# Output projection to FFN router: prompt sum of squares folded on VectorE, and the prompt modulation on ScalarE rescheduled

A Trainium2 kernel in raw Bass, reviewed for correctness before it was run.

## The reference

~~~python
import math
import jax, jax.numpy as jnp
from jax import lax
import numpy as np
D_MODEL = 1024
BATCH = 1
SEQ = 256
DEPTH = 1
DEC_BATCH = 8
DEC_SEQ = 8
PAST_LEN = 1024
PAGE_SIZE = 128
HEAD_DIM = 64
N_FOX_HEADS = 8
N_MOBA_HEADS = 8
FOX_WIDTH = N_FOX_HEADS * HEAD_DIM
MOBA_WIDTH = N_MOBA_HEADS * HEAD_DIM
IN_WIDTH = 3 * FOX_WIDTH + N_FOX_HEADS + 3 * MOBA_WIDTH
FOX_QBLOCK = 128
MOBA_BLOCK = 256
MOBA_TOPK = 3
MOBA_QCHUNK = 16
T5_BUCKETS = 32
T5_MAX_DIST = 128
N_GROUPS = 4
EXPERTS_PER_GROUP = 8
N_EXPERTS = N_GROUPS * EXPERTS_PER_GROUP
TOPK_IN_GROUP = 2
D_EXPERT = D_MODEL // 4
MOE_ROW_BLOCK = 128
RMS_EPS = 1e-6
kernel_name = 'hymba_fox_moba_hmoe_decode_step'
def rmsnorm(x, g):
    xf = x.astype(jnp.float32)
    y = xf * lax.rsqrt(jnp.mean(xf * xf, axis=-1, keepdims=True) + RMS_EPS)
    return (y * g.astype(jnp.float32)).astype(x.dtype)
def ada_modulation(c, w_ada, b_ada):
    m = jnp.einsum('bd,de->be', jax.nn.silu(c), w_ada) + b_ada
    return jnp.split(m[:, None, :], 6, axis=-1)
def modulate(h, shift, scale):
    return h * (1.0 + scale) + shift
def masked_softmax(s, mask):
    return jax.nn.softmax(jnp.where(mask, s.astype(jnp.float32), -jnp.inf), axis=-1)
def t5_bucket(rel):
    max_exact = T5_BUCKETS // 2
    rel = jnp.maximum(rel, 0)
    relf = jnp.maximum(rel, 1).astype(jnp.float32)
    large = max_exact + (jnp.log(relf / max_exact) / math.log(T5_MAX_DIST / max_exact)
                         * (T5_BUCKETS - max_exact)).astype(jnp.int32)
    large = jnp.minimum(large, T5_BUCKETS - 1)
    return jnp.where(rel < max_exact, rel, large)
def project(h, w_in, b_forget):
    B, S, _ = h.shape
    z = jnp.einsum('bsd,de->bse', h, w_in)
    widths = [FOX_WIDTH] * 3 + [N_FOX_HEADS] + [MOBA_WIDTH] * 3
    cuts = [int(c) for c in np.cumsum(widths)[:-1]]
    fq, fk, fv, fg, mq, mk, mv = jnp.split(z, cuts, axis=-1)
    logf = jax.nn.log_sigmoid(fg.astype(jnp.float32) + b_forget.astype(jnp.float32))
    hf = lambda t: t.reshape(B, S, N_FOX_HEADS, HEAD_DIM)
    hm = lambda t: t.reshape(B, S, N_MOBA_HEADS, HEAD_DIM)
    return hf(fq), hf(fk), hf(fv), logf, hm(mq), hm(mk), hm(mv)
def fox_attend(q, k, v, fq, fk, q_pos, k_pos):
    s = jnp.einsum('bqhd,bthd->bhqt', q, k).astype(jnp.float32) * HEAD_DIM ** -0.5
    s = s + fq[..., :, None] - fk[..., None, :]
    p = masked_softmax(s, k_pos[None, :] <= q_pos[:, None])
    return jnp.einsum('bhqt,bthd->bqhd', p.astype(v.dtype), v)
def fox_prompt(q, k, v, logf):
    B, S, H, Dh = q.shape
    F = jnp.cumsum(logf, axis=1).transpose(0, 2, 1)
    pos = jnp.arange(S, dtype=jnp.int32)
    nqb = S // FOX_QBLOCK
    q_blk = q.reshape(B, nqb, FOX_QBLOCK, H, Dh).transpose(1, 0, 2, 3, 4)
    f_blk = F.reshape(B, H, nqb, FOX_QBLOCK).transpose(2, 0, 1, 3)
    p_blk = pos.reshape(nqb, FOX_QBLOCK)
    out = lax.map(lambda a: fox_attend(a[0], k, v, a[1], F, a[2], pos), (q_blk, f_blk, p_blk))
    return out.transpose(1, 0, 2, 3, 4).reshape(B, S, H * Dh)
def fox_sample(q, k, v, logf, cache_k, cache_v, cache_logf, page_table):
    DB, DS, H, Dh = q.shape
    past_k = cache_k[page_table].reshape(DB, -1, H, Dh)
    past_v = cache_v[page_table].reshape(DB, -1, H, Dh)
    past_l = cache_logf[page_table].reshape(DB, -1, H)
    past_len = past_k.shape[1]
    k_all = jnp.concatenate([past_k, k], axis=1)
    v_all = jnp.concatenate([past_v, v], axis=1)
    F = jnp.cumsum(jnp.concatenate([past_l.astype(jnp.float32), logf], axis=1), axis=1).transpose(0, 2, 1)
    k_pos = jnp.arange(past_len + DS, dtype=jnp.int32)
    q_pos = k_pos[past_len:]
    out = fox_attend(q, k_all, v_all, F[..., past_len:], F, q_pos, k_pos)
    return out.reshape(DB, DS, H * Dh)
def pad_to_blocks(t, n_blocks):
    pad = n_blocks * MOBA_BLOCK - t.shape[1]
    return jnp.pad(t, ((0, 0), (0, pad), (0, 0), (0, 0)))
def block_means(k_pad):
    B, T, H, Dh = k_pad.shape
    kb = k_pad.reshape(B, T // MOBA_BLOCK, MOBA_BLOCK, H, Dh).astype(jnp.float32)
    return kb.mean(axis=2).astype(k_pad.dtype)
def moba_attend(q, q_pos, k_pad, v_pad, k_mean, t5_bias):
    B, Q, H, Dh = q.shape
    NB = k_mean.shape[1]
    n_sel = min(MOBA_TOPK, NB)
    own = (q_pos // MOBA_BLOCK).astype(jnp.int32)
    gate = jnp.einsum('bqhd,bnhd->bhqn', q, k_mean).astype(jnp.float32)
    gate = jnp.where(jnp.arange(NB)[None, :] < own[:, None], gate, -jnp.inf)
    _, sel = lax.top_k(gate, n_sel)
    sel_ok = jnp.arange(n_sel)[None, :] < own[:, None]
    blk = jnp.concatenate([sel.astype(jnp.int32),
                           jnp.broadcast_to(own[:, None], (B, H, Q, 1))], axis=-1)
    blk_ok = jnp.concatenate([jnp.broadcast_to(sel_ok, (B, H, Q, n_sel)),
                              jnp.ones((B, H, Q, 1), dtype=bool)], axis=-1)
    ns = blk.shape[-1]
    kb = k_pad.reshape(B, NB, MOBA_BLOCK, H, Dh)
    vb = v_pad.reshape(B, NB, MOBA_BLOCK, H, Dh)
    bi = jnp.arange(B)[:, None, None, None]
    hi = jnp.arange(H)[None, :, None, None]
    kg = kb[bi, blk, :, hi]
    vg = vb[bi, blk, :, hi]
    key_pos = blk[..., None] * MOBA_BLOCK + jnp.arange(MOBA_BLOCK, dtype=jnp.int32)
    rel = q_pos[:, None, None] - key_pos
    mask = blk_ok[..., None] & (rel >= 0)
    bias = t5_bias.T[hi[..., None], t5_bucket(rel)].astype(jnp.float32)
    s = jnp.einsum('bqhd,bhqnkd->bhqnk', q, kg).astype(jnp.float32) * HEAD_DIM ** -0.5 + bias
    p = masked_softmax(s.reshape(B, H, Q, ns * MOBA_BLOCK), mask.reshape(B, H, Q, ns * MOBA_BLOCK))
    return jnp.einsum('bhqm,bhqmd->bqhd', p.astype(vg.dtype),
                      vg.reshape(B, H, Q, ns * MOBA_BLOCK, Dh))
def moba_prompt(q, k, v, t5_bias):
    B, S, H, Dh = q.shape
    nb = -(-S // MOBA_BLOCK)
    k_pad = pad_to_blocks(k, nb)
    v_pad = pad_to_blocks(v, nb)
    k_mean = block_means(k_pad)
    nqc = S // MOBA_QCHUNK
    q_c = q.reshape(B, nqc, MOBA_QCHUNK, H, Dh).transpose(1, 0, 2, 3, 4)
    p_c = jnp.arange(S, dtype=jnp.int32).reshape(nqc, MOBA_QCHUNK)
    out = lax.map(lambda a: moba_attend(a[0], a[1], k_pad, v_pad, k_mean, t5_bias), (q_c, p_c))
    return out.transpose(1, 0, 2, 3, 4).reshape(B, S, H * Dh)
def moba_sample(q, k, v, cache_k, cache_v, page_table, t5_bias):
    DB, DS, H, Dh = q.shape
    past_k = cache_k[page_table].reshape(DB, -1, H, Dh)
    past_v = cache_v[page_table].reshape(DB, -1, H, Dh)
    past_len = past_k.shape[1]
    nb = -(-(past_len + DS) // MOBA_BLOCK)
    k_pad = pad_to_blocks(jnp.concatenate([past_k, k], axis=1), nb)
    v_pad = pad_to_blocks(jnp.concatenate([past_v, v], axis=1), nb)
    q_pos = past_len + jnp.arange(DS, dtype=jnp.int32)
    out = moba_attend(q, q_pos, k_pad, v_pad, block_means(k_pad), t5_bias)
    return out.reshape(DB, DS, H * Dh)
def merge_groups(o_fox, o_moba, g_fox, g_moba, w_out):
    o = jnp.concatenate([rmsnorm(o_fox, g_fox), rmsnorm(o_moba, g_moba)], axis=-1)
    return jnp.einsum('bse,ed->bsd', o, w_out)
def grouped_expert_mlp(h, expert_id, weight, w1, w3, w2):
    N, D = h.shape
    A = N * TOPK_IN_GROUP
    flat_e = expert_id.reshape(A).astype(jnp.int32)
    flat_tok = jnp.arange(A, dtype=jnp.int32) // TOPK_IN_GROUP
    flat_w = weight.reshape(A)
    order = jnp.argsort(flat_e)
    e_sorted = flat_e[order]
    tok_sorted = flat_tok[order]
    counts = jnp.bincount(flat_e, length=N_EXPERTS)
    start = jnp.cumsum(counts) - counts
    padded = (counts + MOE_ROW_BLOCK - 1) // MOE_ROW_BLOCK * MOE_ROW_BLOCK
    pend = jnp.cumsum(padded)
    pstart = pend - padded
    dest = pstart[e_sorted] + (jnp.arange(A, dtype=jnp.int32) - start[e_sorted])
    n_blocks = -(-(A + N_EXPERTS * (MOE_ROW_BLOCK - 1)) // MOE_ROW_BLOCK)
    rows = jnp.zeros((n_blocks * MOE_ROW_BLOCK, D), h.dtype).at[dest].set(h[tok_sorted])
    block_e = jnp.clip(jnp.searchsorted(pend, jnp.arange(n_blocks) * MOE_ROW_BLOCK, side='right'),
                       0, N_EXPERTS - 1)
    def block_mlp(a):
        xb, e = a
        return (jax.nn.silu(xb @ w1[e]) * (xb @ w3[e])) @ w2[e]
    y = lax.map(block_mlp, (rows.reshape(n_blocks, MOE_ROW_BLOCK, D), block_e)).reshape(-1, D)
    contrib = y[dest] * flat_w[order][:, None].astype(y.dtype)
    return jnp.zeros((N, D), y.dtype).at[tok_sorted].add(contrib)
def hier_moe(h, w_rg, b_rg, w_re, b_re, w1, w3, w2):
    N = h.shape[0]
    hf = h.astype(jnp.float32)
    g_logits = jnp.einsum('nd,dg->ng', hf, w_rg.astype(jnp.float32)) + b_rg.astype(jnp.float32)
    g_prob = jax.nn.softmax(g_logits, axis=-1)
    g_idx = jnp.argmax(g_logits, axis=-1)
    g_w = jnp.take_along_axis(g_prob, g_idx[:, None], axis=-1)
    e_logits = (jnp.einsum('nd,de->ne', hf, w_re.astype(jnp.float32)) + b_re.astype(jnp.float32))
    e_logits = jnp.take_along_axis(e_logits.reshape(N, N_GROUPS, EXPERTS_PER_GROUP),
                                   g_idx[:, None, None], axis=1)[:, 0]
    top_p, top_i = lax.top_k(jax.nn.softmax(e_logits, axis=-1), TOPK_IN_GROUP)
    top_p = top_p / jnp.sum(top_p, axis=-1, keepdims=True)
    expert_id = g_idx[:, None].astype(jnp.int32) * EXPERTS_PER_GROUP + top_i
    return grouped_expert_mlp(h, expert_id, g_w * top_p, w1, w3, w2)
def ffn_sublayer(x, shift, scale, gate, g, w_rg, b_rg, w_re, b_re, w1, w3, w2):
    B, S, D = x.shape
    h = modulate(rmsnorm(x, g), shift, scale)
    y = hier_moe(h.reshape(B * S, D), w_rg, b_rg, w_re, b_re, w1, w3, w2).reshape(B, S, D)
    return x + gate * y
def setup_inputs(seed: int = 0) -> dict:
    key = jax.random.key(seed)
    ks = jax.random.split(key, 32)
    D = D_MODEL
    n_pages = PAST_LEN // PAGE_SIZE
    n_used = DEC_BATCH * n_pages
    n_phys = (5 * n_used + 3) // 4
    nrm = lambda k, shape, s=1.0: s * jax.random.normal(k, shape, jnp.float32)
    page_table = jax.random.permutation(ks[7], n_phys)[:n_used].reshape(DEC_BATCH, n_pages).astype(jnp.int32)
    b_forget = jnp.broadcast_to(jnp.linspace(1.0, 5.0, N_FOX_HEADS), (DEPTH, N_FOX_HEADS)) \
        + nrm(ks[14], (DEPTH, N_FOX_HEADS), 0.1)
    return {
        'x_prompt': nrm(ks[0], (BATCH, SEQ, D)),
        'x_sample': nrm(ks[1], (DEC_BATCH, DEC_SEQ, D)),
        'cache_fox_k': nrm(ks[2], (DEPTH, n_phys, PAGE_SIZE, N_FOX_HEADS, HEAD_DIM)),
        'cache_fox_v': nrm(ks[3], (DEPTH, n_phys, PAGE_SIZE, N_FOX_HEADS, HEAD_DIM)),
        'cache_fox_logf': jax.nn.log_sigmoid(3.0 + nrm(ks[4], (DEPTH, n_phys, PAGE_SIZE, N_FOX_HEADS))),
        'cache_moba_k': nrm(ks[5], (DEPTH, n_phys, PAGE_SIZE, N_MOBA_HEADS, HEAD_DIM)),
        'cache_moba_v': nrm(ks[6], (DEPTH, n_phys, PAGE_SIZE, N_MOBA_HEADS, HEAD_DIM)),
        'page_table': page_table,
        'c_prompt': nrm(ks[8], (BATCH, D)),
        'c_sample': nrm(ks[9], (DEC_BATCH, D)),
        'w_ada': nrm(ks[10], (DEPTH, D, 6 * D), 0.5 * D ** -0.5),
        'b_ada': nrm(ks[11], (DEPTH, 6 * D), 0.02),
        'g_attn': 1.0 + nrm(ks[12], (DEPTH, D), 0.02),
        'w_in': nrm(ks[13], (DEPTH, D, IN_WIDTH), D ** -0.5),
        'b_forget': b_forget,
        'g_out_fox': 1.0 + nrm(ks[15], (DEPTH, FOX_WIDTH), 0.02),
        'g_out_moba': 1.0 + nrm(ks[16], (DEPTH, MOBA_WIDTH), 0.02),
        't5_bias': nrm(ks[17], (T5_BUCKETS, N_MOBA_HEADS), 0.3),
        'w_out': nrm(ks[18], (DEPTH, D, D), D ** -0.5),
        'g_ffn': 1.0 + nrm(ks[19], (DEPTH, D), 0.02),
        'w_router_group': nrm(ks[20], (DEPTH, D, N_GROUPS), D ** -0.5),
        'b_router_group': nrm(ks[21], (DEPTH, N_GROUPS), 0.01),
        'w_router_expert': nrm(ks[22], (DEPTH, D, N_EXPERTS), D ** -0.5),
        'b_router_expert': nrm(ks[23], (DEPTH, N_EXPERTS), 0.01),
        'w1': nrm(ks[24], (DEPTH, N_EXPERTS, D, D_EXPERT), D ** -0.5),
        'w3': nrm(ks[25], (DEPTH, N_EXPERTS, D, D_EXPERT), D ** -0.5),
        'w2': nrm(ks[26], (DEPTH, N_EXPERTS, D_EXPERT, D), D_EXPERT ** -0.5),
        'g_final': 1.0 + nrm(ks[27], (D,), 0.02),
    }
def reference(x_prompt, x_sample, cache_fox_k, cache_fox_v, cache_fox_logf, cache_moba_k, cache_moba_v,
              page_table, c_prompt, c_sample, w_ada, b_ada, g_attn, w_in, b_forget, g_out_fox, g_out_moba,
              t5_bias, w_out, g_ffn, w_router_group, b_router_group, w_router_expert, b_router_expert,
              w1, w3, w2, g_final):
    xp, xs = x_prompt, x_sample
    p_fk, p_fv, p_fl, p_mk, p_mv = [], [], [], [], []
    s_fk, s_fv, s_fl, s_mk, s_mv = [], [], [], [], []
    for l in range(DEPTH):
        mp = ada_modulation(c_prompt, w_ada[l], b_ada[l])
        ms = ada_modulation(c_sample, w_ada[l], b_ada[l])
        hp = modulate(rmsnorm(xp, g_attn[l]), mp[0], mp[1])
        fq, fk, fv, fl, mq, mk, mv = project(hp, w_in[l], b_forget[l])
        o = merge_groups(fox_prompt(fq, fk, fv, fl), moba_prompt(mq, mk, mv, t5_bias),
                         g_out_fox[l], g_out_moba[l], w_out[l])
        xp = xp + mp[2] * o
        p_fk.append(fk); p_fv.append(fv); p_fl.append(fl); p_mk.append(mk); p_mv.append(mv)
        hs = modulate(rmsnorm(xs, g_attn[l]), ms[0], ms[1])
        fq, fk, fv, fl, mq, mk, mv = project(hs, w_in[l], b_forget[l])
        o_fox = fox_sample(fq, fk, fv, fl, cache_fox_k[l], cache_fox_v[l], cache_fox_logf[l], page_table)
        o_moba = moba_sample(mq, mk, mv, cache_moba_k[l], cache_moba_v[l], page_table, t5_bias)
        xs = xs + ms[2] * merge_groups(o_fox, o_moba, g_out_fox[l], g_out_moba[l], w_out[l])
        s_fk.append(fk); s_fv.append(fv); s_fl.append(fl); s_mk.append(mk); s_mv.append(mv)
        xp = ffn_sublayer(xp, mp[3], mp[4], mp[5], g_ffn[l], w_router_group[l], b_router_group[l],
                          w_router_expert[l], b_router_expert[l], w1[l], w3[l], w2[l])
        xs = ffn_sublayer(xs, ms[3], ms[4], ms[5], g_ffn[l], w_router_group[l], b_router_group[l],
                          w_router_expert[l], b_router_expert[l], w1[l], w3[l], w2[l])
    y_prompt = rmsnorm(xp, g_final)
    y_sample = rmsnorm(xs, g_final)
    new_fox_k_prompt = jnp.stack(p_fk)
    new_fox_v_prompt = jnp.stack(p_fv)
    new_fox_logf_prompt = jnp.stack(p_fl)
    new_moba_k_prompt = jnp.stack(p_mk)
    new_moba_v_prompt = jnp.stack(p_mv)
    new_fox_k_sample = jnp.stack(s_fk)
    new_fox_v_sample = jnp.stack(s_fv)
    new_fox_logf_sample = jnp.stack(s_fl)
    new_moba_k_sample = jnp.stack(s_mk)
    new_moba_v_sample = jnp.stack(s_mv)
    return (y_prompt, y_sample, new_fox_k_prompt, new_fox_v_prompt, new_fox_logf_prompt,
            new_moba_k_prompt, new_moba_v_prompt, new_fox_k_sample, new_fox_v_sample,
            new_fox_logf_sample, new_moba_k_sample, new_moba_v_sample)
_drawn_inputs = setup_inputs
def setup_inputs(seed=0):
    import zlib
    import numpy as np
    out = dict(_drawn_inputs(seed))
    spreads = {}
    factors = {'g_attn': 2.99,
     'g_out_fox': 8.0,
     'g_out_moba': 8.0,
     'g_ffn': 4.374,
     'b_router_group': 8.0,
     'b_router_expert': 6.949,
     'g_final': 3.087}
    for name, (base, spread) in spreads.items():
        noise = np.random.default_rng([zlib.crc32(name.encode()), seed]).standard_normal(out[name].shape)
        drawn = base * np.exp(spread * noise) if base else spread * noise
        out[name] = __import__('jax').numpy.asarray(drawn.astype(out[name].dtype))
    for name, factor in factors.items():
        out[name] = (out[name] * factor).astype(out[name].dtype)
    return out
~~~

## The kernel before

This version passed the check below.

Parts that the change does not touch are left out, as marked.

~~~python
from contextlib import ExitStack
import numpy as np
import concourse.bass as bass
from concourse import mybir
F32 = mybir.dt.float32
I32 = mybir.dt.int32
U32 = mybir.dt.uint32
ALU = mybir.AluOpType
ACT = mybir.ActivationFunctionType
AX = mybir.AxisListType
P = 128
D = 1024
KC = D // P
NP = 256
NB = 8
NQ = 8
NS = NB * NQ
NT = NP + NS
TILES = [(0, P), (P, P), (2 * P, NS)]
H = 8
HD = 64
W = H * HD
PC = W // P
PAGES = 8
PAGE = 128
NSEQ = NB + 1
NEG = -1.0e30
EPS = 1e-6
NG, EPG = 4, 8
NE = NG * EPG
DE = 256
FC = DE // P
BLK = 64
ASSIGN = 2 * NT
SORTED = ASSIGN + BLK
MAXOV = (ASSIGN - 1) // BLK
BUCKETS = 32
MOD_SHIFT1, MOD_SCALE1, MOD_GATE1, MOD_SHIFT2, MOD_SCALE2, MOD_GATE2 = range(6)
CONST = {}
_at = 0
for _n, _w in [("ident", P), ("ones", P), ("pick", P), ("pick_own", P), ("causal", 2 * P), ("before", P),
# ... lines 42 to 44 left out
    if _n == "suf_lo":
        NCONST = _at
    CONST[_n] = (_at, _at + _w)
    _at += _w
NEARLY = CONST["back_no"][0] - NCONST
NLATE = P
REV = 256
FWD = 144
WROW = 384 + NQ + FWD
WREP = 32
# ... lines 55 to 96 left out
def trunk_kernel(nc, ins, outs):
# ... lines 98 to 103 left out
    scr_f = nc.dram_tensor("scr_f", (H, NP), F32).ap()
    scr_w = nc.dram_tensor("scr_w", (H, WREP, WROW), F32).ap()
    scr_h = nc.dram_tensor("scr_h", (NT, D), F32).ap()
    scr_g = nc.dram_tensor("scr_g", (NSEQ, D), F32).ap()
    scr_y = nc.dram_tensor("scr_y", (ASSIGN + MAXOV * BLK, D), F32).ap()
    y_halves = scr_y[0:ASSIGN, :].rearrange("r (h n) -> (r h) n", h=2)
    with ExitStack() as ctx:
        def sb(name, shape, dt=F32):
            return ctx.enter_context(nc.sbuf_tensor(name, shape, dt))
        def sem(name):
            return ctx.enter_context(nc.semaphore(name))
        RS = 3
        SLOT = 8 * D
        ES = 4
        ESLOT = 2 * KC * DE + FC * D
# ... lines 119 to 236 left out
        NJ = ASSIGN // P
# ... lines 238 to 245 left out
        A = region(3072, 192).rearrange("p (a t n) -> p a t n", a=2, t=3)
# ... lines 247 to 279 left out
        ps = [ctx.enter_context(nc.psum_tensor(f"ps{i}", [P, 512], F32)) for i in range(8)]
# ... lines 281 to 301 left out
        S = {n: sem(n) for n in names}
        rows_in = [(k_in[0], 32 * NB), (k_in[1], 32 * NB), (v_in[0], 32 * NB), (v_in[1], 32 * NB), (head_in, 64)]
        block = ctx.enter_context(nc.Block())
        HELD = ES + 2
        LOAD_TURNS = (NE - HELD) // HELD
        TURNS = LOAD_TURNS - 1
        FIRST = HELD + 1
        LAST = FIRST + TURNS * HELD
# ... lines 310 to 315 left out
        PROJ = ([(True, 2, j * P, j) for j in range(8)]
                + [(False, 3, 0, (0, t)) for t in range(3)] + [(True, 3, W + j * P, 8 + j) for j in range(4)]
                + [(True, 4, j * P, 12 + j) for j in range(4)] + [(False, 4, W, (1, t)) for t in range(3)])
        SAMPLE_VALUES = (10, 21)
        FIN_TILES = (2, 0, 1)
# ... lines 321 to 330 left out
        TOK_ROUNDS = ([(0, t, hf) for t in range(2) for hf in range(2)]
# ... lines 332 to 336 left out
        ADA_SLOT = [1, 2, 0, 0, 0, 1]
        ADA_FREE = [1, 1, 2, 3, 4, 3]
        ADA_IN = [2, 1, 2, 3, 4, 5]
        WIN_SLOT = {2: 0, 3: 1, 4: 2}
        WIN_IN = {2: 1, 3: 4, 4: 2}
# ... lines 342 to 345 left out
        OUT_ROUNDS = ([(m, 0, NP) for m in range(4)] + [(m, 0, NT) for m in range(4, KC)]
                      + [(m, NP, NT) for m in range(4)])
        OUT_BANK = [4, 5, 6, 7, 2, 3, 4, 5, 6, 7, 2, 3]
        KEY_BANK = [5, 5, 5, 6, 4, 6]
# ... lines 350 to 471 left out
        def _(pool):
# ... lines 473 to 545 left out
            for p in range(2, NB):
                load_keys(p)
                load_values(p)
            pool.wait_ge(S["ssq2"], 2)
            pool.dma_start(back_no, consts[:, NCONST + NEARLY:]).then_inc(small_in, 16)
            pool.wait_ge(S["htok_tp"], 12)
# ... lines 552 to 571 left out
            def store_block(e):
                pool.wait_ge(S["y_ev_a"], e + 1)
                pool.wait_ge(S["y_ev_v"], e + 1)
                pool.indirect_dma_start(y_halves, bass.IndirectOffsetOnAxis(y_row[:, e:e + 1], 0),
                                        y_last if e == NE - 1 else y_st[:, e % 2, :],
                                        None, bounds_check=2 * ASSIGN - 1, oob_is_err=False
                                        ).then_inc(S[f"y_dma{e % 2}"], 16)
# ... lines 579 to 608 left out
        def _(act):
# ... lines 610 to 615 left out
            act.wait_ge(S["head_tp"], 1)
            nc.scalar.activation(c_sig, ps[4][:, 0:KC * NSEQ], ACT.Exp, scale=-1.0).then_inc(S["c_exp"], 1)
            for k in range(0, KC, 2):
                act.wait_ge(S["x_tp"], k + 1)
                nc.scalar.copy(xT[:, k, :], ps[k % 4][:, 0:NT]).then_inc(S["x_ev_a"], 1)
            for k in range(KC):
                act.wait_ge(*((S["x_ev_a"], k // 2 + 1) if k % 2 == 0 else (S["x_ev_v"], k // 2 + 1)))
                if k == 0:
                    act.wait_ge(S["head_ev"], 2)
# ... lines 625 to 635 left out
            def proj_round(r):
                act.wait_ge(S["proj_mm"], r + 1)
                if r == SAMPLE_VALUES[0]:
# ... lines 639 to 641 left out
                    return
                dst, src, scale = proj_evac(r)
                nc.scalar.activation(dst, src, ACT.Copy, scale=scale).then_inc(S["proj_a"], 1)
            def value_rows_out(g):
                vp, vs, done = ((o_fv_p, o_fv_s, S["out_fox"]), (o_mv_p, o_mv_s, S["out_moba"]))[g]
# ... lines 647 to 668 left out
            act.wait_ge(S["fg_v"], 2)
            nc.scalar.activation(ez, az, ACT.Exp, scale=-1.0).then_inc(S["fg_a"], 1)
            proj_round(4)
            act.wait_ge(S["fg_v"], 3)
# ... lines 673 to 707 left out
            def prompt_exp(n):
                act.wait_ge(S["pr_max"], 3 * (n + 1))
                for j in range(2):
                    nc.scalar.activation(pr_p[n % 4][j], pr_p[n % 4][j], ACT.Exp,
                                         bias=pr_m[:, n % 4, j:j + 1], accum_out=pr_l[:, n % 4, j:j + 1]
                                         ).then_inc(S["pr_exp"], 1)
            for p in range(9):
# ... lines 715 to 724 left out
            def pick(p):
                nc.scalar.activation(pick_b[p % 2], const("pick"), ACT.Copy, scale=const("of_seq")[:, p:p + 1])
                nc.scalar.activation(pick_own_b[p % 2], const("pick_own", NS), ACT.Copy,
                                     scale=const("of_seq_own", NS)[:, p:p + 1]).then_inc(S["pick_set"], 1)
            def turned_keys(p, j0, j1):
                for j in range(j0, j1, 2):
# ... lines 731 to 733 left out
            def pair_exp(p):
                act.wait_ge(S["bias_set"], p + 1)
                for n in range(4):
                    q, a = n // 2, n % 2
                    nc.scalar.activation(
                        p_nat[:, 512 * q:512 * q + 512].rearrange("p (t a x) -> p a t x", a=2, t=4)[:, a],
                        ps[q][:, 256 * a:256 * a + 256].rearrange("p (t x) -> p t x", t=4), ACT.Exp,
                        bias=bias5[:, n:n + 1], accum_out=sum5[:, n:n + 1])
                nc.scalar.activation(p_nat[:, D:], ps[2][:, 0:NS], ACT.Exp, bias=bias5[:, 4:5],
                                     accum_out=sum5[:, 4:5]).then_inc(S["p_exp"], 1)
            def pair_turned(p):
# ... lines 745 to 753 left out
                    act.wait_ge(S["ossq"], g)
                for j in range(PC):
                    nc.scalar.activation(sq_early[j], oT[:, g * PC + j, 0:NP], ACT.Square).then_inc(S["osq"], 1)
            def prompt_roots():
                for g in range(2):
                    act.wait_ge(S["var_done"], 2 + g)
                    nc.scalar.activation(mr_p[g], mr_p[g], ACT.Sqrt).then_inc(S["sqrt_done"], 1)
            pick(0)
            turned_keys(0, 0, 16)
            pick(1)
            turned_keys(1, 0, 8)
            pair_exp(0)
            turned_keys(1, 8, 16)
            for p in range(NB):
                if 0 < p < NB - 1:
                    turned_keys(p + 1, 0, 16)
                if p < 2:
                    prompt_squares(p)
                if p == 2:
                    prompt_roots()
                pair_turned(p)
                if p + 2 < NB:
                    pick(p + 2)
                if p + 1 < NB:
                    pair_exp(p + 1)
            nc.scalar.activation(root_load, const("ones")[:, 0:1], ACT.Sqrt)
            act.wait_ge(S["o_done"], 4 * NB)
            for g in range(2):
                nc.scalar.activation(sq[:, g * PC:(g + 1) * PC, NP:], oT[:, g * PC:(g + 1) * PC, NP:], ACT.Square
                                     ).then_inc(S["osq_s"], 1)
            for g in range(2):
                act.wait_ge(S["var_done"], 4 + g)
                nc.scalar.activation(mr_s[g], mr_s[g], ACT.Sqrt).then_inc(S["sqrt_done"], 1)
            for r, (k, t0, t1) in enumerate(OUT_ROUNDS):
                act.wait_ge(S["wo_done"], r + 1)
                nc.scalar.activation(sq[:, k, t0:t1], xT[:, k, t0:t1], ACT.Square).then_inc(S["sq2"], 1)
                if r == 8:
                    act.wait_ge(S["var_done"], 6)
                    nc.scalar.activation(rstd[:, 0:NP], rstd[:, 0:NP], ACT.Sqrt).then_inc(S["sqrt_done"], 1)
            act.wait_ge(S["var_done"], 7)
            nc.scalar.activation(rstd[:, NP:], rstd[:, NP:], ACT.Sqrt).then_inc(S["sqrt_done"], 1)
            for k in range(KC):
                act.wait_ge(S["h2_normed"], k + 1)
                a, b = [modT[:, m * KC + k, 0:1] for m in (MOD_SCALE2, MOD_SHIFT2)]
                nc.scalar.activation(hT[:, k, 0:NP], hT[:, k, 0:NP], ACT.Identity, scale=a, bias=b
                                     ).then_inc(S["h2_prompt"], 1)
            for r in range(12):
                act.wait_ge(S["htok_tp"], r + 1)
                dst, src = tok_evac(r)
                nc.scalar.copy(dst, src).then_inc(S["htok_ev"], 1)
                which, t, hf = TOK_ROUNDS[r]
                if (which, hf) == (1, 1):
                    t0, n = TILES[t]
                    act.wait_ge(S["htok_ev"], r + 1)
                    act.dma_start(scr_h[t0:t0 + n, :], h_tok[0:n, t, :]).then_inc(S["h_out"], 16)
            act.wait_ge(S["lg_ready"], 1)
            nc.scalar.activation(gex, gex, ACT.Exp).then_inc(S["r_a"], 1)
            act.wait_ge(S["lg_ready"], 2)
            nc.scalar.activation(tex, tex, ACT.Exp).then_inc(S["r_a"], 1)
            act.wait_ge(S["g2_tp"], 1)
            for hf in range(2):
                nc.scalar.copy(g2_row[:, 512 * hf:512 * hf + 512], ps[hf][0:NSEQ, :]).then_inc(S["g2_ev"], 1)
            act.wait_ge(S["g2_ev"], 2)
            act.dma_start(scr_g, g2_row).then_inc(c_in, 16)
            for j in range(ASSIGN // P):
                act.wait_ge(S["sort_tp"], 2 * j + 1)
                nc.scalar.copy(h_sort[:, 0:4, j * P:(j + 1) * P],
                               ps[4 + 2 * (j % 2)][:, :].rearrange("p (k n) -> p k n", k=4)).then_inc(S["sorted_a"], 1)
            def block_exp(e, par, hidden_full, done):
                act.wait_ge(hidden_full, e + 1)
                nc.scalar.activation(e_sig[:, par, :], ps[par][:, 0:P], ACT.Exp, scale=-1.0).then_inc(done, 1)
            def block_turned(e, par):
                act.wait_ge(S["hid_tp"], e + 1)
                nc.scalar.copy(hid_t[:, par, :, :], ps[6][:, 0:P].rearrange("p (f t) -> p f t", f=FC)
                               ).then_inc(S["hid_t"], 1)
            def block_y_act(par, before, done):
                act.wait_ge(out_mm, done)
                if before is not None:
                    act.wait_ge(S[f"y_dma{par}"], before * 16)
                nc.scalar.copy(y_st[0:BLK, par, :], ps[2 + par][0:BLK, :]).then_inc(S["y_ev_a"], 1)
            def store_overflow(i):
                act.wait_ge(S["y_ev_a"], i + NE + 1)
                act.wait_ge(S["y_ev_v"], i + NE + 1)
                for hf in range(2):
                    act.dma_start(scr_y[bass.ds(i * BLK + ASSIGN, BLK), 512 * hf:512 * hf + 512],
# ... lines 839 to 841 left out
            def act_step(e):
                block_exp(e, e % 2, S["h_mm"], S["h_exp"])
                block_turned(e - 1, (e - 1) % 2)
                if e >= 2:
                    block_y_act(e % 2, e // 2 - 1 if e >= 4 else None, e - 1)
            for e in range(1, FIRST):
                act_step(e)
# ... lines 849 to 870 left out
            def final_root(i):
# ... lines 872 to 877 left out
                act.wait_ge(S["fin_sq"], i + 1)
                nc.scalar.activation(ss, ss, ACT.Sqrt, scale=1.0 / D, bias=eps_col[0:n, :]).then_inc(S["fin_sqrt"], 1)
            nc.scalar.activation(root_load, const("ones")[:, 0:1], ACT.Sqrt)
            for i in range(3):
                final_root(i)
        @block.vector
        def _(v):
# ... lines 885 to 912 left out
            def modulate_sample(x, m_scale, m_shift):
                sv = x[:, :, NP:].rearrange("p k (b i) -> p k b i", b=NB)
                a = modT[:, m_scale * KC:(m_scale + 1) * KC, :]
                s = modT[:, m_shift * KC:(m_shift + 1) * KC, :]
                link(tt(sv, sv, a[:, :, 1:].unsqueeze(3).broadcast_to([P, KC, NB, NQ]), ALU.mult))
                return tt(sv, sv, s[:, :, 1:].unsqueeze(3).broadcast_to([P, KC, NB, NQ]), ALU.add)
            v.wait_ge(S["ssq_done"], 1)
            inv_rms(rstd[:], ps[5][:, 0:NT], D)
            v.wait_ge(S["x_ev_a"], 4)
            link(normed(hT, xT))
            def mod_add(m):
                v.wait_ge(S["mod_tp"], m + 1)
                tt(modT[:, KC * m:KC * m + KC, :].rearrange("p (s h) q -> p h s q", h=2),
                   ps[4][:, 0:256].rearrange("p (h s q) -> p h s q", h=2, s=4)[:, :, :, 0:NSEQ],
                   parT[:, KC * m:KC * m + KC].rearrange("p (s h) -> p h s", h=2).unsqueeze(3)
                   .broadcast_to([P, 2, 4, NSEQ]), ALU.add).then_inc(S["mod_ev"], 1)
            def mod_gain(m, at):
                a = modT[:, m * KC:(m + 1) * KC, :]
                link(stt(a, a, 1.0, parT[:, at:at + KC].unsqueeze(2).broadcast_to([P, KC, NSEQ]), ALU.add, ALU.mult))
            for m in range(2):
                mod_add(m)
            v.wait_ge(S["mod_ev"], 2)
            mod_gain(MOD_SCALE1, 48)
            modulate_sample(hT, MOD_SCALE1, MOD_SHIFT1)
            for k in range(KC):
                a, b = [modT[:, m * KC + k, 0:1] for m in (MOD_SCALE1, MOD_SHIFT1)]
                ts(hT[:, k, 0:NP], hT[:, k, 0:NP], a, b, ALU.mult, ALU.add).then_inc(S["h_done"], 1)
            v.wait_ge(cst_in, 16)
            v.wait_ge(table_in, 16)
# ... lines 942 to 945 left out
            def proj_round(r):
                v.wait_ge(S["proj_mm"], r + 1)
                if r == SAMPLE_VALUES[1]:
# ... lines 949 to 951 left out
                    return
                dst, src, scale = proj_evac(r)
                ts(dst, src, scale, None, ALU.mult).then_inc(S["proj_v"], 1)
            def key_rows(r):
                g, t = r // 3, r % 3
# ... lines 957 to 975 left out
            link(stt(lfT[:], lfT[:], 0.0, ez, ALU.min, ALU.subtract))
            nc.vector.tensor_tensor_scan(f_cum[:, 0:P], const("ones", H), lfT[:, 0:P], 0.0, ALU.mult, ALU.add
                                         ).then_inc(S["f_ready"], 1)
            v.wait_ge(S["f_ready"], 1)
            nc.vector.tensor_tensor_scan(f_cum[:, P:NP], const("ones", H), lfT[:, P:NP], f_cum[:, P - 1:P],
                                         ALU.mult, ALU.add).then_inc(S["f_ready"], 1)
            v.wait_ge(S["logf_in"], 16)
# ... lines 983 to 1027 left out
            v.wait_ge(S["mod_ev"], 5)
            mod_gain(MOD_SCALE2, 56)
            proj_round(19)
            v.wait_ge(S["near_in"], 16 * H)
# ... lines 1032 to 1049 left out
            def prompt_max(n):
                tab = (fox_tab, moba_tab)[n // H][:, n % H, :]
                tab0 = fox_tab0[:, n, :] if n < H else tab[:, P:]
                v.wait_ge(S["pr_smm"], n // 2 + 1)
                if n >= 4:
                    v.wait_ge(S["pr_tp"], n - 3)
                bank = ps[2 * (n // 2 % 2) + n % 2]
                for j, (a, b, bias) in enumerate(((0, P, tab0), (P, 3 * P, tab))):
                    nc.vector.tensor_tensor_reduce(pr_p[n % 4][j], bank[:, a:b], bias, 1.0, NEG,
                                                   ALU.add, ALU.max, pr_m[:, n % 4, j:j + 1]
                                                   ).then_inc(S["pr_max"], 1)
# ... lines 1061 to 1091 left out
            def pair_bias(p):
                v.wait_ge(S["s_mm"], p + 1)
                if p == 0:
                    v.wait_ge(S["cb_done"], 1)
                else:
                    v.wait_ge(S["p_exp"], p)
                for q in range(2):
# ... lines 1099 to 1131 left out
            for p in range(NB):
# ... lines 1133 to 1141 left out
                if p == 4:
                    for k in range(KC):
                        stt(oT[:, k, 0:NP], oT[:, k, 0:NP], parT[:, 64 + k:65 + k], mr_p[k // PC], ALU.mult, ALU.mult
                            ).then_inc(S["on_done"], 1)
                if p + 1 < NB:
                    pair_bias(p + 1)
                if p < 2:
                    v.wait_ge(S["ossq"], p + 1)
                    ts(mr_p[p], ps[5][:, 0:NP], 1.0 / W, EPS, ALU.mult, ALU.add).then_inc(S["var_done"], 1)
                pair_scaled(p)
            pair_output(NB - 1)
            for g in range(2):
                v.wait_ge(S["ossq_s"], g + 1)
                ts(mr_s[g], ps[g][:, 0:NS], 1.0 / W, EPS, ALU.mult, ALU.add).then_inc(S["var_done"], 1)
            for g in range(2):
                v.wait_ge(S["sqrt_done"], 4 + g)
                link(nc.vector.reciprocal(mr_s[g], mr_s[g]))
                og = oT[:, g * PC:(g + 1) * PC, NP:]
                link(tt(og, og, mr_s[g].unsqueeze(1).broadcast_to([P, PC, NS]), ALU.mult))
                tt(og, og, parT[:, 64 + g * PC:64 + (g + 1) * PC].unsqueeze(2).broadcast_to([P, PC, NS]), ALU.mult
                   ).then_inc(S["on_done"], 1)
            gate = modT[:, MOD_GATE1 * KC:(MOD_GATE1 + 1) * KC, :]
            so = region(17408, NS)
            def out_round(r):
                m, t0, t1 = OUT_ROUNDS[r]
                v.wait_ge(S["wo_mm"], r + 1)
                bank = ps[OUT_BANK[r]]
                if t1 == NT:
                    link(tt(so.rearrange("p (b i) -> p b i", b=NB),
                            bank[:, NP - t0:NT - t0].rearrange("p (b i) -> p b i", b=NB),
                            gate[:, m, 1:].unsqueeze(2).broadcast_to([P, NB, NQ]), ALU.mult))
                    last = tt(xT[:, m, NP:], xT[:, m, NP:], so, ALU.add)
                if t0 == 0:
                    if t1 == NT:
                        link(last)
                    last = stt(xT[:, m, 0:NP], bank[:, 0:NP], gate[:, m, 0:1], xT[:, m, 0:NP], ALU.mult, ALU.add)
                last.then_inc(S["wo_done"], 1)
                if t1 == NT:
                    v.wait_ge(S["wo_done"], r + 1)
            def prompt_h(k0, k1):
                for k in range(k0, k1):
                    tt(hT[:, k, 0:NP], xT[:, k, 0:NP], rstd[:, 0:NP], ALU.mult).then_inc(S["h2_normed"], 1)
            for r in range(9):
                out_round(r)
            v.wait_ge(S["ssq2"], 1)
            ts(rstd[:, 0:NP], ps[0][:, 0:NP], 1.0 / D, EPS, ALU.mult, ALU.add).then_inc(S["var_done"], 1)
            v.wait_ge(S["sqrt_done"], 6)
            link(nc.vector.reciprocal(rstd[:, 0:NP], rstd[:, 0:NP]))
            out_round(9)
            out_round(10)
            prompt_h(0, 4)
            out_round(11)
            prompt_h(4, KC)
            v.wait_ge(S["ssq2"], 2)
            ts(rstd[:, NP:], ps[1][:, 0:NS], 1.0 / D, EPS, ALU.mult, ALU.add).then_inc(S["var_done"], 1)
            v.wait_ge(S["sqrt_done"], 7)
            link(nc.vector.reciprocal(rstd[:, NP:], rstd[:, NP:]))
            link(tt(hT[:, :, NP:], xT[:, :, NP:], rstd[:, NP:].unsqueeze(1).broadcast_to([P, KC, NS]), ALU.mult))
            modulate_sample(hT, MOD_SCALE2, MOD_SHIFT2).then_inc(S["h2_normed"], 1)
            link(nc.vector.memset(lg, 0.0))
            link(nc.vector.memset(ones32, 1.0))
            nc.vector.memset(eps_col, EPS)
            v.wait_ge(S["r_mm"], 1)
            for t, (_, n) in enumerate(TILES):
                link(tt(lg[0:n, t, :], ps[1 + t][0:n, 0:36], brow[0:n, :], ALU.add))
            link(nc.vector.tensor_reduce(gmax, lg[:, :, 0:NG], AX.X, ALU.max))
            link(tt(gtop, lg[:, :, 0:NG], gmax.unsqueeze(2).broadcast_to([P, 3, NG]), ALU.is_equal))
            tt(gex, lg[:, :, 0:NG], gmax.unsqueeze(2).broadcast_to([P, 3, NG]), ALU.subtract
               ).then_inc(S["lg_ready"], 1)
            link(stt(gval, gtop, -float(NE), const("iota32")[:, 0:NG].unsqueeze(1).broadcast_to([P, 3, NG]),
                     ALU.mult, ALU.add))
            link(nc.vector.tensor_reduce(gmin, gval, AX.X, ALU.min))
            link(tt(gout, gval, gmin.unsqueeze(2).broadcast_to([P, 3, NG]), ALU.not_equal))
            link(stt(sel_e.rearrange("p t (g e) -> p t g e", g=NG), gout.unsqueeze(3).broadcast_to([P, 3, NG, EPG]),
                     NEG, lg[:, :, NG:].rearrange("p t (g e) -> p t g e", g=NG), ALU.mult, ALU.add))
            for t in range(3):
                link(nc.vector.max(em8[:, t, :], sel_e[:, t, :]))
                link(nc.vector.max_index(ei8[:, t, :], em8[:, t, :], sel_e[:, t, :]))
            tt(tex.unsqueeze(2), em8[:, :, 1:2], em8[:, :, 0:1], ALU.subtract).then_inc(S["lg_ready"], 1)
            link(nc.vector.tensor_copy(ids, ei8[:, :, 0:2].rearrange("p t a -> p a t")))
            link(tt(A.rearrange("p a t n -> p (a t) n"), const("iota32").unsqueeze(1).broadcast_to([P, 6, NE]),
                    ids.rearrange("p a t -> p (a t)").unsqueeze(2).broadcast_to([P, 6, NE]), ALU.is_equal))
            link(nc.vector.memset(A[NS:, :, 2, :], 0.0))
            tt(Asum, A[:, 0], A[:, 1], ALU.add).then_inc(S["sel_rdy"], 1)
# ... lines 1226 to 1293 left out
            def overflow_tables(part):
                if part == 0:
# ... lines 1296 to 1299 left out
                    link(nc.vector.tensor_reduce(ov_tab[:, 1, :], ov_b, AX.X, ALU.add))
                else:
                    link(tt(ov_b, jb, ovb[0:1, :].unsqueeze(1).broadcast_to([1, MAXOV, NE]), ALU.subtract))
                    link(ts(ov_b, ov_b, float(BLK), float(BLK), ALU.mult, ALU.add))
# ... lines 1304 to 1322 left out
            def dve_step(e):
                hidden(e, e % 2, S["h_exp"], S["hid"])
                if e >= 2:
                    block_y(e % 2, e // 2 - 1 if e >= 4 else None, e - 1)
            for e in range(FIRST):
                dve_step(e)
# ... lines 1329 to 1357 left out
            def final_norm(i):
# ... lines 1359 to 1362 left out
                v.wait_ge(S["fin_v"], 2 * i + 1)
                for c0 in ((0, 512) if i == 2 else (0,)):
                    c1 = D if i < 2 else c0 + 512
                    x = x_tok2[0:n, t, c0:c1]
                    stt(x, x, ss_f[0:n, t:t + 1], gfin[0:n, c0:c1], ALU.mult, ALU.mult).then_inc(S["fin_v"], 1)
# ... lines 1368 to 1374 left out
        def _(pe):
# ... lines 1376 to 1383 left out
            for k in range(KC):
                if k >= 4:
                    pe.wait_ge(S["x_ev_a" if k % 2 == 0 else "x_ev_v"], (k - 4) // 2 + 1)
                for t, (t0, n) in enumerate(TILES):
                    last = tp(ps[k % 4][:, t0:t0 + n], x_tok[0:n, t, k * P:(k + 1) * P], const("ident", n)[:, 0:n])
                last.then_inc(S["x_tp"], 1)
            def sum_squares(bank, src, chunks, sig, base, done, freed=None):
                for j, k in enumerate(chunks):
                    pe.wait_ge(sig, base + k + 1)
                    last = mm(ps[bank][:, 0:NT], ones, src[:, k, :], start=(j == 0), stop=(j == len(chunks) - 1))
                    if j == 0 and freed is not None:
                        last.then_inc(freed, 1)
                last.then_inc(done, 1)
            def ada_mm(m):
                if m == 1:
                    pe.wait_ge(S["ada_half"], 16)
                else:
                    pe.wait_ge(ring_in[ADA_SLOT[m]], 16 * ADA_IN[m])
                if m >= 2:
# ... lines 1403 to 1435 left out
            def forget_gate():
# ... lines 1437 to 1441 left out
                last.then_inc(S["fg_mm"], 1)
                mm(ps[7][0:H, 0:REV + FWD], t5[:], dist_oh, start=True, stop=True).then_inc(S["t5_mm"], 1)
            def key_rows(r):
                g, t = r // 3, r % 3
# ... lines 1446 to 1481 left out
            def table_rows():
                pe.wait_ge(S["lf_ev"], 1)
                pe.wait_ge(S["mod_ev"], 5)
                mm(ps[4][0:64, 256:256 + NS], lft_rep,
                   const("neg_prefix", NS), start=True, stop=True)
                pe.wait_ge(S["suf_done"], 1)
                pe.wait_ge(S["ada_row"], 6)
# ... lines 1489 to 1493 left out
            def proj_round(r):
# ... lines 1495 to 1498 left out
                if r >= 4:
                    pe.wait_ge(S["proj_a" if r % 2 == 0 else "proj_v"], (r - 4) // 2 + 1)
                wv = slot[at].rearrange("p (k e) -> p k e", k=KC)
                for k in range(KC):
                    if r == 0:
                        pe.wait_ge(S["h_done"], k + 1)
                    if transposed:
                        last = mm(ps[r % 4][:, 0:NT], wv[:, k, col:col + P], hT[:, k, :],
                                  start=(k == 0), stop=(k == KC - 1))
                    elif r in SAMPLE_VALUES:
                        for hf in range(2):
                            last = mm(ps[r % 4][NS * hf:NS * hf + NS, 0:256], hT[:, k, NP:],
                                      wv[:, k, col + 256 * hf:col + 256 * hf + 256],
                                      start=(k == 0), stop=(k == KC - 1))
                    else:
                        t0, n = TILES[d[1]]
                        last = mm(ps[r % 4][0:n, :], hT[:, k, t0:t0 + n], wv[:, k, col:col + W],
                                  start=(k == 0), stop=(k == KC - 1))
                    if r in (8, 15) and k == 0:
# ... lines 1518 to 1554 left out
            def prompt_scores(p):
                if p >= 2:
                    pe.wait_ge(S["pr_max"], 3 * (2 * p - 3) + 2)
                else:
                    pe.wait_ge(S["tab_rows"], 3)
                c = 8 * (p // 4) + p % 4
                for q0, q1 in ((0, P), (P, NP)):
                    for r in range(2):
                        rows = slice(64 * r, 64 * r + 64)
                        last = mm(ps[2 * (p % 2) + r][:, q0:q0 + q1], qkT[rows, c, q0:q1], qkT[rows, c + 4, 0:q1],
                                  start=True, stop=True)
                last.then_inc(S["pr_smm"], 1)
            def prompt_transpose(n):
# ... lines 1568 to 1597 left out
            def turn_keys(p):
                for g in range(2):
                    pe.wait_ge(k_in[g], 16 * 2 * (p + 1))
                    kd = slot[0][:, 4096 * g:4096 * g + 4096].rearrange("p (q t n) -> p q t n", q=2, t=4)
                    for k in range(8):
# ... lines 1603 to 1606 left out
                        if j >= 4:
                            pe.wait_ge(S["kt_v" if j % 2 else "kt_a"], 8 * p + (j - 4) // 2 + 1)
                        for t in range(4):
                            last = tp(ps[4 + k % 4][:, t * P:(t + 1) * P], kd[:, q, t, c * P:(c + 1) * P], ident)
                        last.then_inc(S["kt_tp"], 1)
            def pair_scores(p):
# ... lines 1613 to 1615 left out
                pk = pick_b[p % 2]
                mm(ps[2][:, 0:NS], pk, tab[:, D:], start=True, stop=False)
                mm(ps[2][:, 0:NS], pick_own_b[p % 2], const("own_mask", NS), start=False, stop=False)
                for q in range(2):
                    mm(ps[q][:, :], pk, tab[:, 512 * q:512 * q + 512], start=True, stop=False)
                for g in range(2):
                    pe.wait_ge(S["kt_a"], 8 * p + 4 * g + 4)
# ... lines 1623 to 1640 left out
            def pair_values(p):
# ... lines 1642 to 1653 left out
                for c in range(PC):
                    last = mm(ps[3][32 * c:32 * c + 32, 0:2 * P].rearrange("p (g n) -> p g n", g=2),
                              p_own[:, 32 * c:32 * c + 32], v_tok[0:NS, :, 2, c * P:(c + 1) * P],
                              start=False, stop=True)
                last.then_inc(S["v_done"], 1)
            def turn_output(p):
# ... lines 1660 to 1663 left out
            def prompt_square_sums(g):
                pe.wait_ge(S["osq"], 4 * g + 4)
                for j in range(PC):
                    last = mm(ps[5][:, 0:NP], ones, sq_early[j], start=(j == 0), stop=(j == PC - 1))
                last.then_inc(S["ossq"], 1)
            pe.wait_ge(S["pr_out"], 8)
            pe.wait_ge(S["pick_set"], 1)
            pe.wait_ge(S["tab_rows"], 4)
            mm(ps[2][:, 64:68], pick_b[0], tab_sum, start=True, stop=True).then_inc(S["cb_mm"], 1)
            pe.wait_ge(S["q_set"], 2)
            turn_keys(0)
            pe.wait_ge(S["cb_done"], 1)
            pair_scores(0)
            for p in range(NB):
                if p + 1 < NB:
                    turn_keys(p + 1)
                if p:
                    turn_output(p - 1)
                if p + 1 < NB:
                    pair_scores(p + 1)
                if p < 2:
                    prompt_square_sums(p)
                turn_pair(p)
                pair_values(p)
            turn_output(NB - 1)
            pe.wait_ge(S["wo_in"], 16)
            pe.wait_ge(S["on_done"], KC)
            wv = slot[0].rearrange("p (k e) -> p k e", k=KC)
            def out_round(r):
                m, t0, t1 = OUT_ROUNDS[r]
                if r >= 6:
                    pe.wait_ge(S["wo_done"], r - 5)
                for k in range(KC):
                    last = mm(ps[OUT_BANK[r]][:, 0:t1 - t0], wv[:, k, m * P:(m + 1) * P], oT[:, k, t0:t1],
                              start=(k == 0), stop=(k == KC - 1))
                last.then_inc(S["wo_mm"], 1)
            out_round(0)
            for g in range(2):
                pe.wait_ge(S["osq_s"], g + 1)
                for k in range(g * PC, (g + 1) * PC):
                    last = mm(ps[g][:, 0:NS], ones, sq[:, k, NP:], start=(k % PC == 0), stop=(k % PC == PC - 1))
                last.then_inc(S["ossq_s"], 1)
            for r in range(1, 4):
                out_round(r)
            pe.wait_ge(S["on_done"], KC + 2)
            for r in range(4, 9):
                out_round(r)
            for k in range(KC):
                pe.wait_ge(S["sq2"], k + 1)
                last = mm(ps[0][:, 0:NP], ones, sq[:, k, 0:NP], start=(k == 0), stop=(k == KC - 1))
            last.then_inc(S["ssq2"], 1)
            for r in range(9, 12):
                out_round(r)
            for j, k in enumerate((4, 5, 6, 7, 0, 1, 2, 3)):
                pe.wait_ge(S["sq2"], 9 + k if k < 4 else 8)
                last = mm(ps[1][:, 0:NS], ones, sq[:, k, NP:], start=(j == 0), stop=(j == KC - 1))
                if j == 0:
                    last.then_inc(S["wo_read"], 1)
            last.then_inc(S["ssq2"], 1)
            def tok_turn(r):
                which, t, hf = TOK_ROUNDS[r]
                src = (xT, hT)[which]
                t0, n = TILES[t]
                if r >= 4:
                    pe.wait_ge(S["htok_ev"], r - 3)
                for c in range(4):
                    last = tp(ps[4 + r % 4][0:n, c * P:(c + 1) * P], src[:, 4 * hf + c, t0:t0 + n], ident)
                last.then_inc(S["htok_tp"], 1)
            pe.wait_ge(S["wo_done"], 12)
            for r in range(4):
                tok_turn(r)
            for k in range(KC):
                pe.wait_ge(S["h2_prompt"], k + 1)
                for t, (t0, n) in enumerate(TILES[0:2]):
                    mm(ps[1 + t][0:n, 0:36], hT[:, k, t0:t0 + n], wr[:, k, :], start=(k == 0), stop=(k == KC - 1))
            pe.wait_ge(S["h2_normed"], KC + 1)
            for k in range(KC):
                last = mm(ps[3][0:NS, 0:36], hT[:, k, NP:], wr[:, k, :], start=(k == 0), stop=(k == KC - 1))
            last.then_inc(S["r_mm"], 1)
            for r in range(4, 12):
                tok_turn(r)
            pe.wait_ge(S["sel_rdy"], 1)
            mm(ps[2][:, 0:96], const("before"), Asum, start=True, stop=False)
            mm(ps[2][:, 32:96], ones, Asum[:, 0:2, :], start=False, stop=False)
            mm(ps[2][:, 64:96], ones, Asum[:, 0, :], start=False, stop=True)
            for t in range(3):
                last = mm(ps[2][:, 96:128], ones, Asum[:, t, :], start=(t == 0), stop=(t == 2))
            last.then_inc(S["rank_mm"], 1)
            gate2 = modT[:, MOD_GATE2 * KC:(MOD_GATE2 + 1) * KC, :]
            for k in range(KC):
                last = tp(ps[k // 4][0:NSEQ, k % 4 * P:(k % 4 + 1) * P], gate2[:, k, :], ident)
# ... lines 1755 to 1845 left out
_INS = ['x_prompt', 'x_sample', 'cache_fox_k', 'cache_fox_v', 'cache_fox_logf', 'cache_moba_k', 'cache_moba_v',
# ... lines 1847 to 1849 left out
_CONSTS = [('consts', make_constants), ('dist_onehot', make_distance_onehot), ('seq_onehot', make_sequence_onehot)]
_OUTS = [(1, NP, D), (NB, NQ, D),
         (1, 1, NP, H, HD), (1, 1, NP, H, HD), (1, 1, NP, H), (1, 1, NP, H, HD), (1, 1, NP, H, HD),
         (1, NB, NQ, H, HD), (1, NB, NQ, H, HD), (1, NB, NQ, H), (1, NB, NQ, H, HD), (1, NB, NQ, H, HD)]
def kernel(**inputs):
# ... lines 1855 to 1859 left out
    ins = [nc.dram_tensor(n, a.shape, mybir.dt.from_np(a.dtype), kind="ExternalInput").ap()
           for n, a in arrays.items()]
    outs = [nc.dram_tensor(f"out_{i}", s, F32, kind="ExternalOutput").ap() for i, s in enumerate(_OUTS)]
# ... lines 1863 to 1866 left out
~~~

## The change

The change shortens the path from the output projection to the FFN's normalised activations. VectorE adds the eight prompt square chunks into `sq[:, 0, 0:NP]` as the projection rounds finish, so TensorE needs a single ones-matmul instead of eight and can issue `out_round(9)` before it. ScalarE modulates the first two prompt chunks before it waits for the sample variance, filling time in which it would otherwise idle.

~~~diff
--- before.py
+++ after.py
@@ -789,15 +789,18 @@
                 nc.scalar.activation(sq[:, k, t0:t1], xT[:, k, t0:t1], ACT.Square).then_inc(S["sq2"], 1)
                 if r == 8:
                     act.wait_ge(S["var_done"], 6)
                     nc.scalar.activation(rstd[:, 0:NP], rstd[:, 0:NP], ACT.Sqrt).then_inc(S["sqrt_done"], 1)
+            def prompt_modulated(k0, k1):
+                for k in range(k0, k1):
+                    act.wait_ge(S["h2_normed"], k + 1)
+                    a, b = [modT[:, m * KC + k, 0:1] for m in (MOD_SCALE2, MOD_SHIFT2)]
+                    nc.scalar.activation(hT[:, k, 0:NP], hT[:, k, 0:NP], ACT.Identity, scale=a, bias=b
+                                         ).then_inc(S["h2_prompt"], 1)
+            prompt_modulated(0, 2)
             act.wait_ge(S["var_done"], 7)
             nc.scalar.activation(rstd[:, NP:], rstd[:, NP:], ACT.Sqrt).then_inc(S["sqrt_done"], 1)
-            for k in range(KC):
-                act.wait_ge(S["h2_normed"], k + 1)
-                a, b = [modT[:, m * KC + k, 0:1] for m in (MOD_SCALE2, MOD_SHIFT2)]
-                nc.scalar.activation(hT[:, k, 0:NP], hT[:, k, 0:NP], ACT.Identity, scale=a, bias=b
-                                     ).then_inc(S["h2_prompt"], 1)
+            prompt_modulated(2, KC)
             for r in range(12):
                 act.wait_ge(S["htok_tp"], r + 1)
                 dst, src = tok_evac(r)
                 nc.scalar.copy(dst, src).then_inc(S["htok_ev"], 1)
@@ -1180,10 +1183,19 @@
                     v.wait_ge(S["wo_done"], r + 1)
             def prompt_h(k0, k1):
                 for k in range(k0, k1):
                     tt(hT[:, k, 0:NP], xT[:, k, 0:NP], rstd[:, 0:NP], ALU.mult).then_inc(S["h2_normed"], 1)
+            def add_square(k):
+                v.wait_ge(S["sq2"], k + 1)
+                add = tt(sq[:, 0, 0:NP], sq[:, 0, 0:NP], sq[:, k, 0:NP], ALU.add)
+                if k < KC - 1:
+                    link(add)
+                else:
+                    add.then_inc(S["on_done"], 1)
             for r in range(9):
                 out_round(r)
+                if r >= 2:
+                    add_square(r - 1)
             v.wait_ge(S["ssq2"], 1)
             ts(rstd[:, 0:NP], ps[0][:, 0:NP], 1.0 / D, EPS, ALU.mult, ALU.add).then_inc(S["var_done"], 1)
             v.wait_ge(S["sqrt_done"], 6)
             link(nc.vector.reciprocal(rstd[:, 0:NP], rstd[:, 0:NP]))
@@ -1707,13 +1719,12 @@
                 out_round(r)
             pe.wait_ge(S["on_done"], KC + 2)
             for r in range(4, 9):
                 out_round(r)
-            for k in range(KC):
-                pe.wait_ge(S["sq2"], k + 1)
-                last = mm(ps[0][:, 0:NP], ones, sq[:, k, 0:NP], start=(k == 0), stop=(k == KC - 1))
-            last.then_inc(S["ssq2"], 1)
-            for r in range(9, 12):
+            out_round(9)
+            pe.wait_ge(S["on_done"], KC + 3)
+            mm(ps[0][:, 0:NP], ones, sq[:, 0, 0:NP], start=True, stop=True).then_inc(S["ssq2"], 1)
+            for r in range(10, 12):
                 out_round(r)
             for j, k in enumerate((4, 5, 6, 7, 0, 1, 2, 3)):
                 pe.wait_ge(S["sq2"], 9 + k if k < 4 else 8)
                 last = mm(ps[1][:, 0:NS], ones, sq[:, k, NP:], start=(j == 0), stop=(j == KC - 1))
~~~

## The check

The check is the build for the chip, then a run in the instruction-level simulator with its race detector on. The run must end, and the outputs must be finite and agree with the reference within bounds. The ways it can end:

A. it passes
B. a data race: two accesses to the same memory (SBUF, PSUM or DRAM) that nothing orders, a PSUM bank conflict among them
C. a semaphore race: a wait that different increments can meet, or an increment or clear that is not ordered with a wait and can change what the wait sees
D. deadlock or hang: instructions wait on each other for ever, whether the build finds the cycle, the simulator stops, or the run times out
E. NaN or inf turns up in an output or on the way
F. wrong values: finite, but they differ from the reference by more than the check allows
G. a read of memory that was never written or still holds another tile's data, or an access out of bounds
H. the build refuses the kernel: no space, an operand or instruction that the hardware rules do not allow, or a check of the builder such as low-precision accumulation
I. the chip stops the program with an error

## The review, before the run

**Square accumulation on VectorE.** `add_square(r - 1)` runs for r = 2..8, so k = 1..7. Each waits `sq2 >= k + 1`. ScalarE rounds 0..7 write `sq[:, k, 0:NP]` in chunk order, so both operands are complete. Adds 1..6 are linked, so each read of `sq[:, 0, 0:NP]` follows the previous write. Round 8 on ScalarE writes `sq[:, 0, NP:NT]`, which is disjoint. Safe.

**`on_done` counts.** There are 8 increments at p == 4, 2 from the sample groups and 1 from `add_square(7)`, giving 11 = KC + 3. All come from VectorE in order. The PE waits are KC, KC + 2 and KC + 3. Safe.

**Deadlock.** `out_round(9)` on PE needs `wo_done >= 4`, and its bank 7 was last read in round 3. `add_square(7)` needs `sq2 >= 8`, hence `wo_done >= 8`, already given. ScalarE at r == 8 waits `var_done` 6, which needs `ssq2` 1, which needs `on_done` 11; none of these needs later ScalarE work. `prompt_modulated(0, 2)` needs `h2_normed` 1 and 2 from `prompt_h(0, 4)`, which VectorE issues before it waits for `ssq2` 2. No cycle.

**Root counts.** `sqrt_done` still reaches 6 at r == 8 and 7 after the sample root. Safe.

**Reuse of `sq`.** Anything ordered after `ssq2` is now also ordered after the adds, through `on_done`. Safe.

**Bank 0.** VectorE read the sample attention sums there before `on_done` reached KC + 2, which PE has waited for. Safe.

**Numerics.** Seven fp32 adds followed by one ones-matmul give the same sum up to rounding.

**Bank 1, the place of least trust.** PE sums the sample squares with `mm(ps[1][:, 0:NS], ones, sq[:, k, NP:], ...)` and signals `ssq2` 2. VectorE then reads `ts(rstd[:, NP:], ps[1][:, 0:NS], ...)` and signals `var_done` 7. The next PE write to that bank is the router's first prompt tile, `mm(ps[1 + t][0:n, 0:36], ...)` with t = 0, k = 0 and `start=True`. It covers columns 0..35 of the 64 that VectorE reads, on all 128 partitions.

The PE waits between the sample sum and that write are these:
- `wo_done >= 12`: VectorE signals this in `out_round(11)`, before it waits for `ssq2` 2. It says nothing about the `ts` read.
- `tok_turn(0..3)`: the `htok_ev` wait applies only for r >= 4, so there is no wait here.
- `h2_prompt >= 1`: this is the only one left.

Before the change, ScalarE raised `h2_prompt` only after `act.wait_ge(S["var_done"], 7)`. That carried the order from the VectorE read through ScalarE to PE. Now `prompt_modulated(0, 2)` runs ahead of that wait. `h2_prompt` 1 and 2 follow only from `h2_normed` 1 and 2 and ScalarE's own earlier rounds, all before the `ts` read.

The k = 0 and k = 1 router matmuls into bank 1 are therefore unordered with VectorE's read. From k = 2 the chain is restored, too late. The four rounds of transposes make the overlap unlikely in time, but they are not synchronisation, and a race detector working from semaphore order should report it. The Trainium skill's PSUM page says a TensorE write and a VectorE access on one bank and quadrant must be guarded by a semaphore, since the hardware does not arbitrate.

**Banks 2 and 3.** Bank 2 (round 10) is covered by `wo_done` 12. Bank 3's router matmul waits `h2_normed >= KC + 1`. Safe.

Chances: A 9%, B 84%, C 2%, D 2%, E 0.5%, F 1%, G 0.5%, H 0.5%, I 0.5%.

Forecast: B

## The result

The version failed with a data race.

~~~text
PsumBankConflict: PSUM bank conflict (core 0): PE WRITE(ps1) and the earlier DVE READ(ps1) both use PSUM bank 1, partitions 0-31, and nothing orders them: the earlier instruction is DVE instruction #511 and engine PE is only synchronized with DVE instructions through #506. Two engines may not access one 2048-byte PSUM bank within the same 32-partition quadrant at the same time, reads included and whether or not their bytes overlap (here partitions 0-127 on DVE and 0-127 on PE): the bank is one single-ported RAM per partition and the hardware does not arbitrate. On trn2 the NEFF runs to completion and NRT reports TRAINIUM_NC_ERROR_TYPE_PSUM_COLLISION (NRT_EXEC_COMPLETED_WITH_ERR, code 1004), a colliding read can return corrupted data and a colliding Activation or DVE write is mostly dropped; measured for every pairing of a PE write, an Activation read or write and a DVE read or write in one block, clean across quadrants and across banks. Order the two with a semaphore wait, or put them on different banks. (neuron-cc's scheduler fences such pairs, in a pass concourse does not run; Tile serializes the accesses to each PSUM bank.)
Prior Instruction I-2989 : DVE TensorScalarPtr wait:S[ssq2]>=2 out=[dt.float32@rstd_set+256:[[320, 128], [1, 64]]] in=[dt.float32@ps1_set:[[512, 128], [1, 64]], 0.0009765625, 0.000001] op0=AluOpType.mult reverse0=False op1=AluOpType.add reverse1=False apply_transpose=False is_tensor_scalar_addr=False is_scalar_tensor_tensor=False is_tensor_tensor_scan=False negate_second_output=False  update:S[var_done]++1
Current Instruction I-5842 :  PE Matmult wait:S[h2_prompt]>=1 out=[dt.float32@ps1_set:[[512, 128], [1, 36]]] in=[dt.float32@wr_set:[[288, 128], [1, 36]], dt.float32@xh_set+2560:[[5120, 128], [1, 128]]] start_tensor_calc=True stop_tensor_calc=False tile_size=(128, 128) tile_position=(0, 0) 
~~~

## The repair

A later version passed the same check. Against the failing version:

~~~diff
--- before.py
+++ after.py
@@ -1737,18 +1737,19 @@
                 t0, n = TILES[t]
                 if r >= 4:
                     pe.wait_ge(S["htok_ev"], r - 3)
                 for c in range(4):
                     last = tp(ps[4 + r % 4][0:n, c * P:(c + 1) * P], src[:, 4 * hf + c, t0:t0 + n], ident)
                 last.then_inc(S["htok_tp"], 1)
             pe.wait_ge(S["wo_done"], 12)
             for r in range(4):
                 tok_turn(r)
+            pe.wait_ge(S["var_done"], 7)
             for k in range(KC):
                 pe.wait_ge(S["h2_prompt"], k + 1)
                 for t, (t0, n) in enumerate(TILES[0:2]):
                     mm(ps[1 + t][0:n, 0:36], hT[:, k, t0:t0 + n], wr[:, k, :], start=(k == 0), stop=(k == KC - 1))
             pe.wait_ge(S["h2_normed"], KC + 1)
             for k in range(KC):
                 last = mm(ps[3][0:NS, 0:36], hT[:, k, NP:], wr[:, k, :], start=(k == 0), stop=(k == KC - 1))
             last.then_inc(S["r_mm"], 1)
             for r in range(4, 12):
~~~

## Why

**Cause.** Three places in the code meet in bank 1.

- TensorE puts the sample square sums there: `mm(ps[1][:, 0:NS], ones, sq[:, k, NP:], ...)`, which ends by raising `ssq2` to 2.
- VectorE reads them: `ts(rstd[:, NP:], ps[1][:, 0:NS], 1.0 / D, EPS, ALU.mult, ALU.add).then_inc(S["var_done"], 1)`. This is the tool's prior instruction, with its `wait:S[ssq2]>=2` and its update of `var_done`.
- TensorE uses the bank again for the router's logits: `mm(ps[1 + t][0:n, 0:36], hT[:, k, t0:t0 + n], wr[:, k, :], ...)`. The tool's current instruction writes `ps1_set`, waits for `h2_prompt>=1` and has `start_tensor_calc=True` with `stop_tensor_calc=False`. That is k = 0, t = 0.

**Why it was ordered before.** TensorE had no direct wait for the read ahead of that router write. It waited for `h2_prompt`, and ScalarE raised the first `h2_prompt` only after `act.wait_ge(S["var_done"], 7)`. The order ran from the VectorE read to ScalarE and from there to TensorE.

**How the change cut it.** `prompt_modulated(0, 2)` now stands ahead of that wait. Beyond ScalarE's own earlier rounds, which all precede the read, `h2_prompt` 1 and 2 therefore need only `h2_normed` 1 and 2, which come from `prompt_h(0, 4)`. VectorE issues that before `out_round(11)`, hence well before the read. The four `tok_turn` rounds add no wait, because theirs starts at `r >= 4`.

**The tool's numbers.** The latest VectorE point TensorE has waited for is `wo_done` 12, the last instruction of `out_round(11)`. After it come the four instructions of `prompt_h(4, KC)` and then the read. If waits are not counted as instructions, the read is five places later, which fits #506 and #511. The numbering rule itself is not shown.

**Repair.** The one added line is `pe.wait_ge(S["var_done"], 7)` before the router loop. The seventh increment of `var_done` is attached to the reading `ts` itself, so TensorE cannot start the router matmuls until that read has completed. This is a real ordering edge and not a silenced check. It covers k = 0 and k = 1, the two trips that had lost their order. From k = 2 the old chain through ScalarE still held.

The line cannot deadlock. TensorE issues the matmuls behind `ssq2` 2 earlier in its own program, and VectorE's path to the `ts` needs nothing from the router.

The early modulation of chunks 0 and 1 stays in place. The new wait is also no later than the old one, which had needed the same `var_done` 7 plus a square root and a modulation.

**Lines with no part in it.** `add_square`, the wait for `on_done` at `KC + 3`, the single ones-matmul into bank 0 and the earlier `out_round(9)` are unchanged in the version that passed. None of them touches bank 1.

**Not settled.** No run shows whether the two accesses overlapped in time, or what any of the versions costs in time.

## On a chip

Harm is possible: the Trainium skill's PSUM page says a TensorE write and a VectorE read of one bank and quadrant at the same time raise `PSUM_COLLISION` and can give wrong read data, and the tool message says the same. By the code, a router write that ran first would also overwrite 36 of the 64 sums that feed `rstd` for the sample. Whether the timing on a chip would bring the two together is not shown, since the transposes in between may keep them apart.

## The review in hindsight

The review forecast the right letter and named the pair the tool reported: the read `ts(rstd[:, NP:], ps[1][:, 0:NS], ...)` against the router matmul with t = 0, k = 0.

The deciding step was to list every wait that TensorE passes between its last sum into bank 1 and its next write there. `wo_done >= 12` was rejected because VectorE signals it before the read, the `tok_turn` waits because they start at `r >= 4`, and that left `h2_prompt >= 1`. Asking what `h2_prompt` 1 now implies showed that the `var_done` 7 link had gone. The tool's "only synchronized with DVE instructions through #506" agrees with that list.

Its limit to k = 0 and k = 1 also holds: `prompt_modulated(2, KC)` still follows the `var_done` wait.

One remark is weaker than the rest. That the transposes make an overlap "unlikely in time" is an estimate with no timing behind it, although the forecast did not depend on it.

## What to carry to other kernels

When signalling work is moved ahead of a wait on one engine, list every other engine that waits for its signal, and ask what that signal used to imply through the wait. A semaphore that names one buffer's readiness may also have been the only thing that freed a PSUM bank. For each reuse of a bank, look for a wait on an increment attached to the last reader itself, as `var_done` 7 is here; such a wait, on a semaphore that only the reader's engine raises, does not hang on the program order of a third engine.
